# A change to a kernel

A Trainium2 kernel in raw Bass. Each change is traced through the code before it is run; then its result is given, and at the end why.

## The inputs

From the reference program:

~~~python
D_MODEL = 2048
BATCH = 1
SEQ = 256
DEPTH = 1
HEAD_DIM = 64
A_HEADS = 16
A_KV_HEADS = 4
A_WINDOW = 128
A_BLOCK = 128
B_HEADS = 8
B_BLOCK = 256
B_TOPK = 3
B_QCHUNK = 32
C_HEADS = 8
C_LATENT = 128
IDX_HEADS = 8
IDX_DIM = 32
C_TOPK_MAX = 256
C_QCHUNK = 128
REL_BUCKETS = 32
REL_MAX_DIST = 2048
N_ATTN_HEADS = A_HEADS + B_HEADS + C_HEADS
PEER_HEADS = 8
PEER_KEYS = 128
PEER_N = PEER_KEYS * PEER_KEYS
PEER_QDIM = 256
PEER_TOPK = 16
PEER_TCHUNK = 128
EPS = 1e-6
NEG = -1e30
IN_SPLITS = (A_HEADS * HEAD_DIM, A_KV_HEADS * HEAD_DIM, A_KV_HEADS * HEAD_DIM,
             B_HEADS * HEAD_DIM, B_HEADS * HEAD_DIM, B_HEADS * HEAD_DIM,
             C_HEADS * HEAD_DIM, C_LATENT, IDX_HEADS * IDX_DIM, IDX_DIM, IDX_HEADS,
             D_MODEL, D_MODEL, D_MODEL)
IN_COLS = sum(IN_SPLITS)
kernel_name = "hybrid_gated_swa_moba_dsa_peer"
_drawn_inputs = setup_inputs
def setup_inputs(seed: int = 0) -> dict:
    key = jax.random.key(seed)
    ks = jax.random.split(key, 18)
    def nrm(k, shape, scale):
        return jax.random.normal(k, shape, jnp.float32) * scale
    L = DEPTH
    return {
        "x": nrm(ks[0], (BATCH, SEQ, D_MODEL), 1.0),
        "rel_bias": nrm(ks[1], (REL_BUCKETS, N_ATTN_HEADS), 0.5),
        "g_mix": 1.0 + nrm(ks[2], (L, D_MODEL), 0.02),
        "w_in": nrm(ks[3], (L, D_MODEL, IN_COLS), D_MODEL ** -0.5),
        "a_sinks": nrm(ks[4], (L, A_HEADS), 0.5),
        "c_lat_gain": 1.0 + nrm(ks[5], (L, C_LATENT), 0.02),
        "c_w_uk": nrm(ks[6], (L, C_LATENT, C_HEADS, HEAD_DIM), C_LATENT ** -0.5),
        "c_w_uv": nrm(ks[7], (L, C_LATENT, C_HEADS, HEAD_DIM), C_LATENT ** -0.5),
        "w_br_a": nrm(ks[8], (L, A_HEADS * HEAD_DIM, D_MODEL), (A_HEADS * HEAD_DIM) ** -0.5),
        "w_br_b": nrm(ks[9], (L, B_HEADS * HEAD_DIM, D_MODEL), (B_HEADS * HEAD_DIM) ** -0.5),
        "w_br_c": nrm(ks[10], (L, C_HEADS * HEAD_DIM, D_MODEL), (C_HEADS * HEAD_DIM) ** -0.5),
        "w_out": nrm(ks[11], (L, D_MODEL, D_MODEL), D_MODEL ** -0.5),
        "g_ffn": 1.0 + nrm(ks[12], (L, D_MODEL), 0.02),
        "peer_w_q": nrm(ks[13], (L, D_MODEL, PEER_HEADS * PEER_QDIM), D_MODEL ** -0.5),
        "peer_sub_keys": nrm(ks[14], (L, PEER_HEADS, 2, PEER_KEYS, PEER_QDIM // 2), (PEER_QDIM // 2) ** -0.5),
        "peer_u": nrm(ks[15], (L, PEER_N, D_MODEL), D_MODEL ** -0.5),
        "peer_v": nrm(ks[16], (L, PEER_N, D_MODEL), 0.25),
        "g_final": 1.0 + nrm(ks[17], (D_MODEL,), 0.02),
    }
def setup_inputs(seed=0):
    import zlib
    import numpy as np
    out = dict(_drawn_inputs(seed))
    spreads = {}
    factors = {'a_sinks': 23.462, 'c_lat_gain': 5.347, 'g_ffn': 10.319, 'g_final': 7.969}
    for name, (base, spread) in spreads.items():
        noise = np.random.default_rng([zlib.crc32(name.encode()), seed]).standard_normal(out[name].shape)
        drawn = base * np.exp(spread * noise) if base else spread * noise
        out[name] = __import__('jax').numpy.asarray(drawn.astype(out[name].dtype))
    for name, factor in factors.items():
        out[name] = (out[name] * factor).astype(out[name].dtype)
    return out
~~~

## The kernel

This version passes the check below. Parts that the changes do not touch are left out, as marked.

~~~python
import math
from contextlib import ExitStack
import numpy as np
import concourse.bass as bass
from concourse import mybir
F32 = mybir.dt.float32
FR = mybir.dt.float32r
U32 = mybir.dt.uint32
ALU = mybir.AluOpType
ACT = mybir.ActivationFunctionType
AX = mybir.AxisListType
P = 128
T, D = 256, 2048
NT = T // P
# ... lines 15 to 21 left out
PH, PKEYS, PTOP = 8, 128, 16
EPS = 1e-6
NEG = -1e30
SCALE = HD ** -0.5
IDX_SCALE = (IDX_DIM ** -0.5) * (IDX_HEADS ** -0.5)
TAKEN = -3.0e38
# ... lines 28 to 40 left out
NRAW, NHL = 4, 2
FIRST_COLS = [CL, IK, IQ, IQ + P, KA, KA + P, VA, VA + P] + [KB + P * j for j in range(4)] + [VB + P * j for j in range(4)]
N_FIRST = len(FIRST_COLS)
PAIRS = 16
TURNED = [0, 6, 7, 12, 13, 14, 15]
WIDE = 512
NWIDE = D // WIDE
N_BR = N_FIRST + 4 * PAIRS
N_OUT = N_BR + NK
N_WQ = N_OUT + NK
LOOPS = {"a": (0, 4, QA), "b": (4, 2, QB), "c": (6, 2, QC)}
# ... lines 52 to 57 stand in the diff
W_INC = 48
RING = 4
NU = NT * PH
def bucket_onehots():
    d = 255 - np.arange(384)
    exact = BUCKETS // 2
    far = np.maximum(d, exact).astype(np.float32)
    large = exact + (np.log(far / np.float32(exact)) / np.float32(math.log(MAX_DIST / exact)) * np.float32(BUCKETS - exact)).astype(np.int32)
    bucket = np.where(d < exact, np.maximum(d, 0), np.minimum(large, BUCKETS - 1))
    out = np.zeros((BUCKETS + 1, 2, 384), np.float32)
    for n, keep in enumerate([(d >= 0) & (d < A_WINDOW), d >= 0]):
        out[np.where(keep, bucket, BUCKETS), n, np.arange(384)] = 1.0
    return out
def build(nc, x, rel_bias, g_mix, w_in, a_sinks, c_lat_gain, c_w_uk, c_w_uv, w_br_a, w_br_b, w_br_c,
# ... lines 72 to 75 left out
    def at(name, kib, shape, dt=F32):
        return nc.alloc_sbuf_tensor_at(name, shape, dt, offset=base + int(kib * K))
    def sem(name):
        return ctx.enter_context(nc.semaphore(name))
# ... lines 80 to 127 left out
    subk = at("subk", 0, [P, 2 * PH, P])
    ct = at("ct", 0, [P, PKEYS, T])
    h2T = at("h2T", 16, [P, NK, T])
    qp_st = at("qp_st", 32, [P, 2, T])
    subkT = at("subkT", 112, [P, 2 * PH, P])
    junk = at("junk", 120, [P, D])
    h2 = at("h2", 128, [P, NT, D])
    sc = at("sc", 144, [P, NU * 2 * PKEYS])
    u_ring = at("u_ring", 160, [P, RING, D])
    sc_w = at("sc_w", 192, [P, 2, PKEYS])
    sc_r = at("sc_r", 193, [P, 2, PKEYS])
    cand = at("cand", 194, [P, PTOP, PTOP])
    iota_i = at("iota_i", 194, [P, P], mybir.dt.int32)
    cand_r = at("cand_r", 195, [P, PTOP, PTOP])
    pick = at("pick", 196, [P, 2, PTOP, PTOP])
    idx_all = at("idx_all", 198, [P, NU * PTOP], U32)
    cw_all = at("cw_all", 199, [P, NU * PTOP])
    key_all = at("key_all", 200, [P, 2, NU * PTOP])
    tv = at("tv", 202.0625, [P, 2, PTOP])
    ti = at("ti", 202.1875, [P, 2, PTOP], U32)
    tif = at("tif", 202.3125, [P, 2, PTOP])
    ts = at("ts", 202.4375, [P, PTOP])
    tp = at("tp", 202.5, [P, PTOP], U32)
    thl = at("thl", 202.5625, [P, 2, PTOP], U32)
    thlf = at("thlf", 202.6875, [P, 2, PTOP])
    esel = at("esel", 202.8125, [P, 2, PTOP])
    eidx = at("eidx", 202.9375, [P, PTOP])
    texp = at("texp", 203, [P, PTOP])
    dots = at("dots", 203.0625, [P, 2, PTOP])
    gel = at("gel", 203.1875, [P, 2, PTOP])
# ... lines 158 to 163 stand in the diff
    one2 = at("one2", 148, [P, 2, GTOK, PKEYS])
    v_hi = at("v_hi", 128, [P, NHL, D], FR)
    v_lo = at("v_lo", 144, [P, NHL, D], FR)
    c_hi = at("c_hi", 192, [P, NHL, T], FR)
    c_lo = at("c_lo", 194, [P, NHL, T], FR)
    gfin = at("gfin", 196, [P, D])
    x1f = at("x1f", 0, [P, NT, D])
    outst = at("outst", 16, [P, NT, D])
    ps = ctx.enter_context(nc.psum_tensor("ps", [P, 8, 512], F32))
    J, S_BANK, O_BANK, T_BANK, PT_BANK = 0, 2, 4, 5, 6
# ... lines 174 to 217 left out
    sm_pass = sem("sm_pass")
# ... lines 219 to 233 left out
    m_lo = sem("m_lo")
    x1_in = sem("x1_in")
    x1_ok = sem("x1_ok")
    sk_in = sem("sk_in")
    sk_pe = sem("sk_pe")
    sk_ev = sem("sk_ev")
    h2_ok = sem("h2_ok")
    ht_pe = sem("ht_pe")
    ht_ev = sem("ht_ev")
    iota_ok = sem("iota_ok")
# ... lines 244 to 249 stand in the diff
    st_ok = sem("st_ok")
    u_in = [sem(f"u_in{i}") for i in range(RING)]
    dot_ok = sem("dot_ok")
    arg_ok = sem("arg_ok")
    th_ok = sem("th_ok")
    cw_ok = sem("cw_ok")
# ... lines 256 to 261 stand in the diff
    v_in = [sem(f"v_in{i}") for i in range(RING)]
    vh_ok = sem("vh_ok")
    vl_ok = sem("vl_ok")
    acc_ok = sem("acc_ok")
    fin_pe = sem("fin_pe")
    res_in = sem("res_in")
    sum_ok = sem("sum_ok")
    fin_in = sem("fin_in")
    o_ok = sem("o_ok")
    out_in = sem("out_in")
# ... lines 272 to 279 left out
    def span(start, size):
        return slice(start, start + size) if isinstance(start, int) else bass.ds(start, size)
    def wait(eng, s, value):
        if not isinstance(value, int) or value > 0:
            eng.wait_ge(s, value)
    def gate_on(eng, s, value, passed):
        if isinstance(value, int):
            return wait(eng, s, value)
        eng.wait_ge(s, value)
        eng.sem_inc(passed, 1)
    def attention_bodies(eng, body):
        for kind, (first, bodies, _) in LOOPS.items():
# ... lines 292 to 295 left out
            with eng.Fori(start, bodies) as i:
                body(kind, i, i + first)
    def peeled(eng, count, body):
        body(0)
        with eng.Fori(1, count) as i:
            body(i)
    def landed(n0, j):
        if isinstance(n0, int):
# ... lines 304 to 307 left out
    def _(sp):
        for t in range(NT):
            sp.dma_start(xin[:, t, :], x_v[:, t, :]).then_inc(x_in, 16)
        for n, c in enumerate(FIRST_COLS):
            wait(sp, lo_done, n - NRAW + 1)
            sp.dma_start(raw[:, n % NRAW], w_in_v[:, :, c:c + P]).then_inc(raw_in[n % NRAW], W_INC)
        def body(kind, i, b):
# ... lines 315 to 317 left out
            for j, c in enumerate(cols):
                sp.wait_ge(lo_done, 8 * b + (N_FIRST + j - NRAW + 1))
                sp.dma_start(raw[:, j % NRAW], w_in_v[:, :, span(c, P)]).then_inc(raw_in[j % NRAW], W_INC)
        attention_bodies(sp, body)
        def branch(i):
            for j in range(NRAW):
                sp.wait_ge(lo_done, NRAW * i + (N_BR + j - NRAW + 1))
                for v, k0, k1 in br_v:
                    sp.dma_start(raw[:, j, k0:k1], v[:, :, span(P * NRAW * i + P * j, P)]).then_inc(raw_in[j], W_INC // 3)
        peeled(sp, NK // NRAW, branch)
        def project(i):
            for j in range(NRAW):
                sp.wait_ge(lo_done, NRAW * i + (N_OUT + j - NRAW + 1))
                sp.dma_start(raw_wide[:, j], w_out_v[:, NRAW * j:NRAW * (j + 1), span(WIDE * i, WIDE)]).then_inc(raw_in[j], W_INC)
# ... lines 332 to 334 left out
        sp.dma_start(gffn[:, :], g_ffn.to_broadcast([P, D])).then_inc(x1_in, 16)
        sp.dma_start(subk[:, :, :], peer_sub_keys[0].rearrange("h s k d -> k (h s) d")).then_inc(sk_in, 16)
        with sp.Fori(1, NK // NRAW) as i:
# ... lines 338 to 343 left out
        with sp.Fori(1, NK // NRAW) as i:
# ... lines 345 to 348 left out
        def load_v(n, slot):
            sp.dma_start(u_ring[:, slot], v_blocks[n] if isinstance(n, int) else v_blocks[bass.ds(n, 1)].rearrange("b p d -> (b p) d")).then_inc(v_in[slot], 16)
        for j in range(RING):
            sp.wait_ge(dot_ok, NU * PTOP - RING + 1 + j)
            load_v(j, j)
        def stream(i0, i1):
            with sp.Fori(i0, i1) as i:
# ... lines 356 to 358 left out
        half = PKEYS // RING // 2
        stream(1, half)
        sp.wait_ge(vl_ok, RING * (half - 1))
        sp.dma_start(gfin[:, :], g_final.rearrange("(a d) -> a d", a=1).to_broadcast([P, D])).then_inc(fin_in, 16)
        sp.dma_start(x1f[:, :, :], x1_d).then_inc(res_in, 16)
        stream(half, PKEYS // RING)
# ... lines 365 to 369 left out
    def _(pool):
# ... lines 371 to 376 left out
        def mask_bias(g):
            pool.wait_ge(b_in[g % 2], 16 * (g // 2 + 1))
            pool.wait_ge(s_read, g)
            m1 = dsa_mask[:, 0:T].unsqueeze(1).to_broadcast([P, 2, T])
            m0 = dsa_mask[:, T:3 * P].unsqueeze(1).to_broadcast([P, 2, P])
            nc.gpsimd.tensor_tensor(cbias[:, :, 0:T], bias_st[:, g % 2], m1, ALU.add).then_inc(cb_ok, 1)
            nc.gpsimd.tensor_tensor(cbias[:, :, T:3 * P], bias_st[:, g % 2, :, P:T], m0, ALU.add).then_inc(cb_ok, 1)
# ... lines 384 to 402 left out
        def merge(i):
            for j in range(NRAW):
                m = NRAW * i + j
                wait(pool, m_lo, m - NRAW + 1)
                pool.wait_ge(m_mul, m + 1)
                nc.gpsimd.tensor_tensor(mtmp[:, j % 2, 0], mtmp[:, j % 2, 0], mtmp[:, j % 2, 1], ALU.add).then_inc(m_sum, 1)
                pool.wait_ge(m_sum, 2 * m + 1)
                nc.gpsimd.tensor_tensor(msum[:, j], mtmp[:, j % 2, 0], mtmp[:, j % 2, 2], ALU.add).then_inc(m_sum, 1)
# ... lines 411 to 413 left out
        def phase(c, par):
            pool.wait_ge(idx_ok, c + 1)
            nc.gpsimd.tensor_copy(stage_u[:, par], idx_all[:, span(PTOP * c, PTOP)]).then_inc(st_ok, 1)
            pool.wait_ge(st_ok, c + 1)
            for k in range(PTOP):
                gate_on(pool, dot_ok, PTOP * c + (k - RING + 1), g_pass)
                pool.indirect_dma_start(u_ring[:, k % RING], None, u_tab,
                                        bass.IndirectOffsetOnAxis(ap=stage_u[:, par, k:k + 1], axis=0)).then_inc(u_in[k % RING], 16)
        phase(0, 0)
        phase(1, 1)
        with pool.Fori(1, NU // 2) as i:
            for par in range(2):
                phase(2 * i + par, par)
    @block.scalar
    def _(act):
# ... lines 429 to 432 left out
        act.dma_start(sinkb[:, :], a_sinks.to_broadcast([P, A_HEADS])).then_inc(const_in, 16)
        act.dma_start(w_uk[:, :], c_w_uk[0].rearrange("c h d -> c (h d)")).then_inc(uk_in, 16)
        act.dma_start(w_uv[:, :], c_w_uv[0].rearrange("c h d -> c (h d)")).then_inc(uk_in, 16)
        def high(n0, j):
            wait(act, blk_done, n0 + (j - NHL + 1))
            act.wait_ge(raw_in[j % NRAW], landed(n0, j))
            nc.scalar.activation(w_hi[:, j % NHL], raw[:, j % NRAW], ACT.Copy).then_inc(hi_done, 1)
# ... lines 440 to 442 left out
        for t in range(NT):
            act.wait_ge(x_in, 16 * NT)
            wait(act, ssq_ok, t)
# ... lines 446 to 450 left out
        nc.scalar.activation(gains[:, :], ps[:, 6, 0:NK + 1], ACT.Copy).then_inc(pre_ev, 1)
        act.wait_ge(pre_pe, 3)
        nc.scalar.activation(bias_rows[:, 0], ps[0:16, 7, 0:384], ACT.Copy, scale=1.0 / SCALE).then_inc(pre_ev, 1)
        nc.scalar.activation(bias_rows[:, 1], ps[0:16, 1, 0:384], ACT.Copy, scale=1.0 / SCALE).then_inc(pre_ev, 1)
# ... lines 455 to 457 left out
        for k in range(NK):
            act.wait_ge(xt_pe, k + 1)
            nc.scalar.activation(act_hi[:, k], ps[:, 2 + k % 4, 0:T], ACT.Copy, scale=gains[:, k:k + 1]).then_inc(xt_hi, 1)
        high(0, 1)
        def turned(n):
# ... lines 463 to 465 left out
            if n == 0:
                nc.scalar.activation(clat[:, :, :], rows, ACT.Copy).then_inc(turn_ev, 1)
# ... lines 468 to 472 left out
            else:
                c = P * (n - 6) if n < 8 else V_B + P * (n - 12)
                nc.scalar.activation(vals[:, :, c:c + P], rows, ACT.Copy).then_inc(turn_ev, 1)
        for n in range(N_FIRST):
# ... lines 477 to 480 left out
            if n in TURNED:
                r = TURNED.index(n)
                wait(act, turn_pe, r - 1)
                nc.scalar.activation(turn_st[:, r % 2], bank[:, 0:T], ACT.Copy).then_inc(evac_done, 1)
            elif n == 1:
                nc.scalar.activation(ikwT[:, :], bank[:, 0:T], ACT.Copy)
                for g in range(4):
                    i = nc.scalar.activation(ikz[32 * g:32 * g + 32, g], bank[0:IDX_DIM, 0:T], ACT.Copy)
                i.then_inc(evac_done, 1)
            elif n < 4:
                nc.scalar.activation(iqT[:, n - 2], bank[:, 0:T], ACT.Copy).then_inc(evac_done, 1)
            elif n < 6:
                for half in range(2):
                    kv = 2 * (n - 4) + half
                    for dst in range(2):
                        i = nc.scalar.activation(kT[64 * dst:64 * dst + 64, T * kv:T * kv + T],
                                                 bank[64 * half:64 * half + 64, 0:T], ACT.Copy)
                i.then_inc(evac_done, 1)
            else:
                c = T * (KT_B + n - 8)
                nc.scalar.activation(kT[:, c:c + T], bank[:, 0:T], ACT.Copy).then_inc(evac_done, 1)
            if n - 1 in TURNED:
                turned(n - 1)
            if n == 3:
                act.wait_ge(ct_pe, 1)
                nc.scalar.activation(cT[:, :], ps[:, T_BANK, 0:T], ACT.Copy, scale=gains[:, NK:NK + 1]).then_inc(ct_ev, 1)
                act.wait_ge(ct_pe, 2)
                nc.scalar.activation(iw[:, :, :], ps[:, O_BANK, 0:T].rearrange("p (t c) -> p t c", t=NT)[:, :, IDX_DIM:IDX_DIM + IDX_HEADS],
                                     ACT.Copy).then_inc(ct_ev, 1)
            if n == 4:
                for j in range(2):
                    act.wait_ge(up_pe, j + 1)
                    c = T * (KT_C + 2 * j)
                    nc.scalar.activation(kT[:, c:c + 2 * T], ps[:, 6 + j, :], ACT.Copy).then_inc(up_ev, 1)
                for t in range(NT):
                    act.wait_ge(up_pe, 3 + t)
                    nc.scalar.activation(vals[:, t, V_C:V_COLS], ps[:, 4 + t, :], ACT.Copy).then_inc(up_ev, 1)
            if 5 <= n < 11:
                unit = n - 5
                act.wait_ge(lg_pe, unit + 1)
                wait(act, lg_use, unit - 1)
                nc.scalar.activation(relu_st[:, unit % 2], ps[:, S_BANK + unit % 2, :], ACT.Relu, scale=IDX_SCALE).then_inc(lg_ev, 1)
        turned(N_FIRST - 1)
        def body(kind, i, b):
            n0 = 8 * b + N_FIRST
            def gate(j):
                act.wait_ge(blk_done, n0 + (j + 1))
                nc.scalar.activation(gates[:, span(6 * T * b + T * (j - 2), T)], ps[:, J + j % 2, 0:T], ACT.Exp,
                                     scale=-1.0).then_inc(evac_done, 1)
            def queries(par):
                act.wait_ge(blk_done, n0 + (par + 1))
                wait(act, s_done, 2 * b + (par - 1))
                nc.scalar.activation(q_st[0:64, par, 0], ps[0:64, J + par, 0:T], ACT.Copy).then_inc(q_ready, 1)
                nc.scalar.activation(q_st[64:P, par, 1], ps[64:P, J + par, 0:T], ACT.Copy).then_inc(evac_done, 1)
            def exps(par):
                act.wait_ge(nm_ok, 2 * b + (par + 1))
                for hh in range(2):
                    for t in range(NT):
                        cols = slice(T, 3 * P) if t == 0 else slice(0, T)
                        ins = nc.scalar.activation(probs[:, par, hh, cols], probs[:, par, hh, cols], ACT.Exp,
                                                   bias=smax[:, par, 1, t, hh:hh + 1], accum_out=rsum[:, par, t, hh:hh + 1])
# ... lines 542 to 544 left out
            def probs_t(par):
                act.wait_ge(pt_done, 2 * b + (par + 1))
                wait(act, pv_done, 2 * b + par)
                nc.scalar.activation(pT[:, 0], ps[:, PT_BANK, 0:3 * P], ACT.Copy)
                nc.scalar.activation(pT[:, 1], ps[:, PT_BANK + 1, 0:3 * P], ACT.Copy).then_inc(pt_ev, 1)
            def outs_t(par):
                act.wait_ge(ot_done, 2 * b + (par + 1))
                nc.scalar.activation(yT[:, span(2 * T * b + T * par, T)], ps[:, T_BANK, 0:T], ACT.Copy).then_inc(y_ev, 1)
# ... lines 553 to 580 left out
        for c in range(4):
            nc.scalar.activation(act_hi[:, 4 * c:4 * c + 4], yT[:, 4 * T * c:4 * T * (c + 1)].rearrange("p (k t) -> p k t", t=T),
                                 ACT.Copy).then_inc(y_hi, 1)
        def merge(i):
            for j in range(NRAW):
# ... lines 586 to 588 left out
                nc.scalar.activation(mg_hi[:, span(T * m, T)], msum[:, j], ACT.Copy).then_inc(m_hi, 1)
        peeled(act, NK // NRAW, merge)
        with act.Fori(0, NK // NRAW - 1) as i:
# ... lines 592 to 595 left out
        for c in range(4):
            act.wait_ge(sk_pe, c + 1)
            nc.scalar.activation(subkT[:, 4 * c:4 * c + 4], ps[:, PT_BANK + c % 2, :].rearrange("p (m k) -> p m k", m=4),
                                 ACT.Copy).then_inc(sk_ev, 1)
        act.wait_ge(x1_ok, NWIDE)
        for t in range(NT):
            act.wait_ge(ssq_ok, 3 + t)
            nc.scalar.activation(junk[:, :], x1[:, t], ACT.Square, accum_out=stat[:, 3 + t, 0:1]).then_inc(ssq_ok, 1)
        for t in range(NT):
            root(3 + t, 1)
        for c in range(2 * NT * 2):
            t, kg = divmod(c, 4)
            act.wait_ge(ht_pe, c + 1)
            nc.scalar.activation(h2T[:, 4 * kg:4 * kg + 4, P * t:P * t + P], ps[:, 2 + c % 4, :].rearrange("p (k t) -> p k t", k=4),
                                 ACT.Copy).then_inc(ht_ev, 1)
# ... lines 611 to 616 stand in the diff
        sc_by_tile = sc[:, :].rearrange("p (t r) -> p t r", t=NT)
        for w in range(2 * PH):
            act.wait_ge(blk_done, N_WQ + w + 1)
            wait(act, s2_pe, w - 1)
            nc.scalar.activation(qp_st[:, w % 2], ps[:, J + w % 2, 0:T], ACT.Copy).then_inc(qp_ev, 1)
# ... lines 622 to 656 stand in the diff
            for par in range(2):
                matrices(2 * i + (GROUPS + par), par, 2 * GTOK * i + (GTOK * par + P))
        act.wait_ge(c_ev, NT * GROUPS)
        def high_v(i):
            for j in range(RING):
                act.wait_ge(v_in[j], 16 * i + 16)
                wait(act, acc_ok, RING * i + (j - NHL + 1))
                nc.scalar.activation(v_hi[:, j % NHL], u_ring[:, j], ACT.Copy)
                nc.scalar.activation(c_hi[:, j % NHL], ct[:, span(RING * i + j, 1)], ACT.Copy).then_inc(vh_ok, 1)
        peeled(act, PKEYS // RING, high_v)
# ... lines 667 to 671 left out
    def _(dve):
        def mean_root(q, cols, count):
            s = stat[:, q]
            dve.wait_ge(ssq_ok, q + 1)
            nc.vector.tensor_scalar(s[:, 2:2 + cols], s[:, 0:cols], 1.0 / count, EPS, ALU.mult, ALU.add).then_inc(ve_ok, 1)
            dve.wait_ge(rt_ok, q + 1)
            nc.vector.reciprocal(s[:, 6:6 + cols], s[:, 4:4 + cols])
            dve.drain()
            nc.vector.tensor_tensor(s[:, 4:4 + cols], s[:, 6:6 + cols], s[:, 6:6 + cols], ALU.mult)
            dve.drain()
            nc.vector.tensor_tensor(s[:, 4:4 + cols], s[:, 4:4 + cols], s[:, 2:2 + cols], ALU.mult)
            dve.drain()
            nc.vector.tensor_scalar(s[:, 4:4 + cols], s[:, 4:4 + cols], -0.5, 1.5, ALU.mult, ALU.add)
            dve.drain()
            nc.vector.tensor_tensor(s[:, 6:6 + cols], s[:, 6:6 + cols], s[:, 4:4 + cols], ALU.mult)
            dve.drain()
        def low(n0, j):
            dve.wait_ge(hi_done, n0 + (j + 1))
            nc.vector.tensor_tensor(w_lo[:, j % NHL], raw[:, j % NRAW], w_hi[:, j % NHL].bitcast(F32), ALU.subtract).then_inc(lo_done, 1)
# ... lines 691 to 693 left out
        for t in range(NT):
            mean_root(t, 1, D)
            nc.vector.tensor_scalar(xin[:, t], xin[:, t], stat[:, t, 6:7], None, ALU.mult).then_inc(xn_ok, 1)
        low(0, 0)
        for k in range(NK):
            dve.wait_ge(xt_hi, k + 1)
            nc.vector.scalar_tensor_tensor(out=act_lo[:, k], in0=ps[:, 2 + k % 4, 0:T], scalar=gains[:, k:k + 1],
                                           in1=act_hi[:, k].bitcast(F32), op0=ALU.mult, op1=ALU.subtract).then_inc(xt_lo, 1)
        low(0, 1)
        def add_logits(unit):
# ... lines 704 to 706 left out
            for m, h in enumerate(heads):
                src = relu_st[:, unit % 2, width * m:width * m + width]
                if h == 0:
                    last = nc.vector.tensor_scalar(part, src, iw[:, t, h:h + 1], None, ALU.mult)
                else:
                    last = nc.vector.scalar_tensor_tensor(out=part, in0=src, scalar=iw[:, t, h:h + 1], in1=part, op0=ALU.mult, op1=ALU.add)
                if m == len(heads) - 1:
                    last.then_inc(lg_use, 1)
                dve.drain()
        def take8(t):
            part = score[:, 0:T] if t else score[:, T:3 * P]
            nc.vector.max(top8[:, :], part)
            dve.drain()
            nc.vector.match_replace(part, top8[:, :], part, TAKEN)
            dve.drain()
        rounds = [(t, r) for r in range(C_TOPK // 8) for t in range(NT)]
        per_block = {11: rounds[0:3], 12: rounds[3:6], 13: rounds[6:9], 14: rounds[9:12], 15: rounds[12:16]}
        for n in range(N_FIRST):
            if n + 2 <= N_FIRST:
                low(0, n + 2)
            if n == 1:
                mean_root(2, 2, LATENT)
                for t in range(NT):
                    nc.vector.tensor_scalar(clat[:, t], clat[:, t], stat[:, 2, 6 + t:7 + t], None, ALU.mult).then_inc(cn_ok, 1)
# ... lines 731 to 740 left out
        nc.vector.tensor_scalar(dsa_mask[:, :], score[:, :], TAKEN / 2, NEG / SCALE, ALU.is_gt, ALU.mult).then_inc(mask_ok, 1)
        def body(kind, i, b):
            n0 = 8 * b + N_FIRST
            def softmax(par):
# ... lines 745 to 749 left out
                gate_on(dve, pt_done, 2 * b + (par - 1), sm_pass)
                for hh in range(2):
                    for t in range(NT):
                        cols = slice(0, T) if t else slice(T, 3 * P)
                        if kind == "c":
                            bias = cbias[:, hh, cols]
                        else:
                            bias = bias_st[:, par, hh] if t else bias_st[:, par, hh, P:T]
                        last = nc.vector.tensor_tensor_reduce(out=probs[:, par, hh, cols], in0=ps[:, S_BANK + hh, cols], in1=bias,
                                                              scale=SCALE, scalar=TAKEN, op0=ALU.add, op1=ALU.max,
                                                              accum_out=smax[:, par, 0, t, hh:hh + 1])
                last.then_inc(s_read, 1)
                dve.drain()
                if kind == "a":
                    sinks = sinkb[:, span(4 * b + 2 * par, 2)]
                    for t in range(NT):
                        nc.vector.tensor_tensor(smax[:, par, 0, t], smax[:, par, 0, t], sinks, ALU.max)
                    dve.drain()
                last = nc.vector.tensor_scalar(smax[:, par, 1], smax[:, par, 0], -1.0, None, ALU.mult)
                if kind == "a":
                    dve.drain()
                    for t in range(NT):
                        last = nc.vector.tensor_tensor(esink[:, par, t], smax[:, par, 1, t], sinks, ALU.add)
                last.then_inc(nm_ok, 1)
            def outputs(par):
                dve.wait_ge(e_done, 2 * b + (par + 1))
                if kind == "a":
                    nc.vector.tensor_tensor(rsum[:, par], rsum[:, par], esink[:, par], ALU.add)
                    dve.drain()
                nc.vector.reciprocal(rsum[:, par], rsum[:, par])
                dve.drain()
                dve.wait_ge(pv_done, 2 * b + (par + 1))
                wait(dve, ot_done, 2 * b + par)
                nc.vector.tensor_tensor(o_st[:, :, :].rearrange("p t (h d) -> p t h d", h=2),
                                        ps[:, O_BANK, 0:2 * P].rearrange("p (t h d) -> p t h d", t=NT, h=2),
                                        rsum[:, par].unsqueeze(3).to_broadcast([P, NT, 2, HD]), ALU.mult).then_inc(o_done, 1)
            def sigmoid(par):
                dve.wait_ge(evac_done, n0 + (5 + 3 * par))
                g = gates[:, span(6 * T * b + 3 * T * par, 3 * T)]
                nc.vector.tensor_scalar(g, g, 1.0, None, ALU.add)
                dve.drain()
                nc.vector.reciprocal(g, g)
# ... lines 792 to 807 left out
        for c in range(4):
            dve.wait_ge(y_hi, c + 1)
            nc.vector.tensor_tensor(act_lo[:, 4 * c:4 * c + 4], yT[:, 4 * T * c:4 * T * (c + 1)].rearrange("p (k t) -> p k t", t=T),
                                    act_hi[:, 4 * c:4 * c + 4].bitcast(F32), ALU.subtract).then_inc(y_lo, 1)
        def merge(i):
            for j in range(NRAW):
                m = NRAW * i + j
                dve.wait_ge(blk_done, m + (N_BR + 1))
                wait(dve, m_sum, 2 * m - 2)
                nc.vector.tensor_tensor(mtmp[:, j % 2, 0:2], ps[:, J + j % 2, :].rearrange("p (g t) -> p g t", g=2),
                                        gates[:, span(3 * T * m, 2 * T)].rearrange("p (g t) -> p g t", g=2), ALU.mult)
                nc.vector.tensor_tensor(mtmp[:, j % 2, 2], ps[:, S_BANK + j % 2, 0:T], gates[:, span(3 * T * m + 2 * T, T)],
                                        ALU.mult).then_inc(m_mul, 1)
                low(NRAW * i + N_BR, j + 2)
                dve.wait_ge(m_hi, m + 1)
                nc.vector.tensor_tensor(mg_lo[:, span(T * m, T)], msum[:, j], mg_hi[:, span(T * m, T)].bitcast(F32),
                                        ALU.subtract).then_inc(m_lo, 1)
        peeled(dve, NK // NRAW, merge)
        dve.wait_ge(x1_in, 32)
        for c in range(NWIDE):
            last_one = c == NWIDE - 1
            for j in range(2 if last_one else 3):
                low(NRAW * c + N_OUT, j + 2)
            dve.wait_ge(blk_done, NRAW * (c + 1) + N_OUT)
            cols = x1[:, :, WIDE * c:WIDE * (c + 1)]
            nc.vector.tensor_tensor(cols, cols, ps[:, 2 * (c % 2):2 * (c % 2) + 2, :], ALU.add).then_inc(x1_ok, 1)
            if not last_one:
                low(NRAW * c + N_OUT, 5)
        for t in range(NT):
            mean_root(3 + t, 1, D)
            nc.vector.scalar_tensor_tensor(out=h2[:, t], in0=x1[:, t], scalar=stat[:, 3 + t, 6:7], in1=gffn[:, :],
# ... lines 839 to 896 stand in the diff
                                           op0=ALU.mult, op1=ALU.add, accum_out=dots[:, par, k:k + 1]).then_inc(dot_ok, 1)
        def gelu_argument(u, par):
            d = dots[:, par]
            dve.drain()
            nc.vector.tensor_tensor(gel[:, 0], d, d, ALU.mult)
            dve.drain()
            nc.vector.tensor_scalar(gel[:, 0], gel[:, 0], 0.044715, 1.0, ALU.mult, ALU.add)
            dve.drain()
            nc.vector.tensor_tensor(gel[:, 0], gel[:, 0], d, ALU.mult).then_inc(arg_ok, 1)
        def coefficients(u, par):
            dve.wait_ge(th_ok, u + 1)
            nc.vector.scalar_tensor_tensor(out=coef[:, par], in0=gel[:, 1], scalar=1.0, in1=dots[:, par], op0=ALU.add, op1=ALU.mult)
# ... lines 909 to 917 stand in the diff
                                           ALU.is_equal, ALU.mult)
            if m == GTOK - 1:
                last.then_inc(oh_ok, 1)
        def phase(c, par, tile, top=True):
            first = isinstance(c, int) and c == 0
            for k in range(PTOP):
                if k == 0 and not first:
                    gelu_argument(c - 1, 1 - par)
# ... lines 926 to 948 stand in the diff
                phase(2 * i + par, par, 0)
        for c in (PH, PH + 1):
            phase(c, c % 2, 1)
        with dve.Fori(PH // 2 + 1, PH - 1) as i:
            for par in range(2):
                phase(2 * i + par, par, 1)
        phase(NU - 2, 0, 1)
        phase(NU - 1, 1, 1, top=False)
        gelu_argument(NU - 1, 1)
        coefficients(NU - 1, 1)
        dve.wait_ge(pk_ev, 2)
# ... lines 960 to 966 stand in the diff
                nc.vector.tensor_tensor(c_lo[:, j % NHL], ct[:, span(RING * i + j, 1)].rearrange("p a t -> p (a t)"),
                                        c_hi[:, j % NHL].bitcast(F32), ALU.subtract)
                nc.vector.tensor_tensor(v_lo[:, j % NHL], u_ring[:, j], v_hi[:, j % NHL].bitcast(F32), ALU.subtract).then_inc(vl_ok, 1)
        dve.wait_ge(res_in, 16)
        dve.wait_ge(fin_in, 16)
        for t in range(NT):
            dve.wait_ge(fin_pe, t + 1)
            nc.vector.tensor_tensor(x1f[:, t], x1f[:, t], ps[:, 4 * t:4 * t + 4, :].rearrange("p a b -> p (a b)"), ALU.add).then_inc(sum_ok, 1)
            mean_root(5 + t, 1, D)
            nc.vector.scalar_tensor_tensor(out=outst[:, t], in0=x1f[:, t], scalar=stat[:, 5 + t, 6:7], in1=gfin[:, :],
                                           op0=ALU.mult, op1=ALU.mult).then_inc(o_ok, 1)
    @block.tensor
    def _(pe):
# ... lines 980 to 997 left out
        for k in range(NK):
            wait(pe, xt_lo, k - 3)
# ... lines 1000 to 1004 left out
        def logits(unit):
            pe.wait_ge(evac_done, 4)
            wait(pe, lg_ev, unit - 1)
# ... lines 1008 to 1012 left out
        def turn(n):
            r = TURNED.index(n)
            pe.wait_ge(evac_done, n + 1)
            wait(pe, turn_ev, r - 1)
# ... lines 1017 to 1021 left out
        for n in range(N_FIRST):
            pe.wait_ge(lo_done, n + 1)
            wait(pe, evac_done, n - 1)
# ... lines 1025 to 1053 left out
        def body(kind, i, b):
# ... lines 1055 to 1059 left out
            def scores(par):
                pe.wait_ge(q_ready, 2 * b + (par + 1))
                pe.wait_ge(evac_done, n0 + (par + 1))
                wait(pe, s_read, 2 * b + par)
                key = T * i if kind == "a" else 2 * T * i + T * ((KT_B if kind == "b" else KT_C) + par)
                for hh in range(2):
                    nc.tensor.matmul(ps[:, S_BANK + hh, 0:T], q_st[:, par, hh, P:T], kT[:, span(key, T)], start=True, stop=True)
                    last = nc.tensor.matmul(ps[:, S_BANK + hh, T:3 * P], q_st[:, par, hh, 0:P], kT[:, span(key, P)], start=True, stop=True)
                last.then_inc(s_done, 1)
            def turn_probs(par):
                pe.wait_ge(e_done, 2 * b + (par + 1))
                wait(pe, pt_ev, 2 * b + par)
# ... lines 1072 to 1075 left out
            def values(par):
                pe.wait_ge(pt_ev, 2 * b + (par + 1))
                wait(pe, o_done, 2 * b + par)
                for hh in range(2):
                    col = HD * i if kind == "a" else 2 * P * i + ((V_B if kind == "b" else V_C) + P * par + HD * hh)
                    nc.tensor.matmul(ps[:, O_BANK, HD * hh:HD * hh + HD], pT[:, hh, T:3 * P], vals[:, 0, span(col, HD)], start=True, stop=True)
                    for s in range(NT):
                        last = nc.tensor.matmul(ps[:, O_BANK, P + HD * hh:P + HD * hh + HD], pT[:, hh, P * s:P * s + P],
                                                vals[:, s, span(col, HD)], start=(s == 0), stop=(s == NT - 1))
                last.then_inc(pv_done, 1)
            def turn_outs(par):
                pe.wait_ge(o_done, 2 * b + (par + 1))
                wait(pe, y_ev, 2 * b + par)
# ... lines 1089 to 1109 left out
        def merge(i):
            for j in range(NRAW):
                pe.wait_ge(lo_done, NRAW * i + (N_BR + j + 1))
                wait(pe, m_mul, NRAW * i + (j - 1))
                waits = None
                if isinstance(i, int) and j == 0:
# ... lines 1116 to 1122 left out
        for c in range(NWIDE):
            wait(pe, x1_ok, c - 1)
# ... lines 1125 to 1134 left out
        for c in range(4):
            wait(pe, sk_ev, c - 1)
# ... lines 1137 to 1139 left out
        for c in range(2 * NT * 2):
            t, kg = divmod(c, 4)
            pe.wait_ge(h2_ok, t + 1)
            wait(pe, ht_ev, c - 3)
# ... lines 1144 to 1150 left out
        def queries(i):
            for j in range(NRAW):
                w = NRAW * i + j
                pe.wait_ge(raw_in[j], landed(NRAW * i + N_WQ, j))
                wait(pe, qp_ev, NRAW * i + (j - 1))
# ... lines 1156 to 1159 left out
                wait(pe, s2_ev, NRAW * i + (j - 1))
                for t in range(NT):
                    last = nc.tensor.matmul(ps[:, S_BANK + j % 2, P * t:P * t + P], qp_st[:, j % 2, P * t:P * t + P],
                                            subkT[:, span(w, 1)], start=True, stop=True)
                last.then_inc(s2_pe, 1)
        peeled(pe, NK // NRAW, queries)
        pe.wait_ge(s2_ev, 2 * PH)
        def turn_picks(tile):
            pe.wait_ge(cw_ok, PH * (tile + 1))
            cols = slice(PICKS * tile, PICKS * (tile + 1))
# ... lines 1170 to 1191 stand in the diff
            for j in range(RING):
                pe.wait_ge(vl_ok, RING * i + (j + 1))
                for t in range(NT):
                    for c in range(4):
                        for m, (vp, cp) in enumerate(PRODUCTS):
                            last = nc.tensor.matmul(ps[:, 4 * t + c, :], c_parts[cp][:, j % NHL, P * t:P * t + P],
                                                    v_parts[vp][:, j % NHL, WIDE * c:WIDE * c + WIDE],
                                                    start=(first and j == 0 and m == 0), stop=(final and j == RING - 1 and m == 2))
                    if final and j == RING - 1:
                        last.then_inc(fin_pe, 1)
# ... lines 1202 to 1204 left out
        with pe.Fori(1, PKEYS // RING - 1) as i:
            add_block(i)
        add_block(PKEYS // RING - 1, final=True)
# ... lines 1208 to 1224 left out
~~~

## The check

Each version is built for the chip and then run in the instruction-level simulator with its race detector on. The run must end, and the outputs must be finite and agree with the reference within bounds. A version can fail by a data race, a semaphore race, a deadlock, NaN or inf, wrong values, a read of memory that it has not written, or a refusal by the build. The simulator fills memory that was never written with NaN and refuses most reads of bytes that still belong to an earlier tile. The race detector takes semaphore waits and drains, with what follows from them, as order. Queue order serves between TensorE's matmuls and transposes, except in the row-tile case below; on another engine it does not order a compute instruction's write after an earlier compute instruction's read, whatever the distance. It also counts as data races, when nothing orders them, two engines on one PSUM bank and 32-partition quadrant, reads included; two matmuls from different row tiles of one tiling mode into one bank and quadrant; and two Pool instructions in which different Q7 cores both read or both write the same 16 partitions, the cores being counted from each operand's start partition. A wait on an engine's compute instruction covers its earlier compute instructions. Most reads of SBUF or PSUM bytes last written under another tensor's name are refused, padding included.

## Change 1, to the kernel above

~~~diff
--- before.py
+++ after.py
@@ -52,6 +52,7 @@
 KT_B, KT_C = 4, 8
 V_B, V_C = A_KV * HD, A_KV * HD + B_HEADS * HD
 V_COLS = V_C + C_HEADS * HD
+PICK_STEPS = 13
 PICKS = PH * PTOP
 GTOK = 4
 GROUPS = P // GTOK
@@ -158,6 +159,7 @@
     coef = at("coef", 203.3125, [P, 2, PTOP])
     stage_u = at("stage_u", 203.4375, [P, 2, PTOP], U32)
     tsum = at("tsum", 203.75, [P, 8])
+    one_col = at("one_col", 203.875, [P, 1])
     pickT = at("pickT", 205.46875, [P, 3, P])
     iota_f = at("iota_f", 206.96875, [P, P])
     one1 = at("one1", 144, [P, 2, GTOK, PKEYS])
@@ -244,6 +246,7 @@
     qp_ev = sem("qp_ev")
     s2_pe = sem("s2_pe")
     s2_ev = sem("s2_ev")
+    sw_ok = sem("sw_ok")
     top_ok = sem("top_ok")
     ex_ok = sem("ex_ok")
     idx_ok = sem("idx_ok")
@@ -256,6 +259,8 @@
     x1_out = sem("x1_out")
     pk_pe = sem("pk_pe")
     pk_ev = sem("pk_ev")
+    ab_ok = sem("ab_ok")
+    o2_ok = sem("o2_ok")
     oh_ok = sem("oh_ok")
     c_pe = sem("c_pe")
     c_ev = sem("c_ev")
@@ -611,6 +616,11 @@
         def exps_of(u):
             act.wait_ge(top_ok, u + 1)
             nc.scalar.activation(texp[:, :], texp[:, :], ACT.Exp, accum_out=tsum[:, 0:1]).then_inc(ex_ok, 1)
+        def scores_of(u):
+            act.wait_ge(s2_ev, 2 * u + 2 if isinstance(u, int) and u < PH else 2 * PH)
+            wait(act, top_ok, u)
+            nc.scalar.activation(sc_w[:, :, :], sc[:, span(2 * PKEYS * u, 2 * PKEYS)].rearrange("p (s k) -> p s k", s=2),
+                                 ACT.Copy).then_inc(sw_ok, 1)
         def tanh_of(u):
             act.wait_ge(arg_ok, u + 1)
             nc.scalar.activation(gel[:, 1], gel[:, 0], ACT.Tanh, scale=math.sqrt(2.0 / math.pi)).then_inc(th_ok, 1)
@@ -622,35 +632,57 @@
             act.wait_ge(s2_pe, w + 1)
             nc.scalar.activation(sc_by_tile[:, :, PKEYS * w:PKEYS * w + PKEYS], ps[:, S_BANK + w % 2, 0:2 * PKEYS].rearrange("p (t k) -> p t k", t=NT),
                                  ACT.Copy).then_inc(s2_ev, 1)
-            if w in (1, 3):
-                exps_of(w // 2)
+            if w == 1:
+                scores_of(0)
+                exps_of(0)
+            if w == 3:
+                scores_of(1)
+            if w == 5:
+                exps_of(1)
+                scores_of(2)
             if w == 8:
                 tanh_of(0)
+            if w == 12:
                 exps_of(2)
         def picks_turned(tile):
             act.wait_ge(pk_pe, tile + 1)
             nc.scalar.activation(pickT[:, :, :], ps[:, 5, 0:3 * P].rearrange("p (a t) -> p a t", a=3), ACT.Copy).then_inc(pk_ev, 1)
+            act.wait_ge(pk_ev, tile + 1)
+        def one_hots(G, par, tok):
+            wait(act, c_pe, G - 1)
+            for m in range(GTOK):
+                last = nc.scalar.activation(one2[:, par, m], iota_f[:, :], ACT.Abs, scale=-1.0, bias=pickT[:, 1, span(tok + m, 1)])
+            last.then_inc(ab_ok, 1)
+            act.wait_ge(ab_ok, G + 1)
+            nc.scalar.activation(one2[:, par], one2[:, par], ACT.Relu, scale=-1.0, bias=one_col[:, :]).then_inc(o2_ok, 1)
         def matrices(G, par, tok):
             act.wait_ge(c_pe, G + 1)
             nc.scalar.activation(ct[:, :, span(tok, GTOK)], ps[:, 6 + par].rearrange("p (t i) -> p i t", t=GTOK), ACT.Copy).then_inc(c_ev, 1)
+        scores_of(3)
         with act.Fori(3, PH) as c:
             tanh_of(c - 2)
             exps_of(c)
+            scores_of(c + 1)
         tanh_of(PH - 2)
         exps_of(PH)
+        scores_of(PH + 1)
         act.wait_ge(x1_out, 16)
-        def phase(c):
+        def phase(c, picking=True, scoring=True):
             tanh_of(c - 1)
-            if not isinstance(c, int) or c < NU - 1:
-                exps_of(c + 1)
             if isinstance(c, int) and c == PH:
                 picks_turned(0)
             for q in range(4):
+                one_hots(GTOK * c + (q - GTOK * PH), q % 2, PTOP * c + (GTOK * q - PTOP * PH))
                 matrices(GTOK * c + (q - GTOK * PH), q % 2, PTOP * c + (GTOK * q - PTOP * PH))
+                if q == 1 and picking:
+                    exps_of(c + 1)
+                if q == 1 and scoring:
+                    scores_of(c + 2)
         phase(PH)
-        with act.Fori(PH + 1, NU - 1) as c:
+        with act.Fori(PH + 1, NU - 2) as c:
             phase(c)
-        phase(NU - 1)
+        phase(NU - 2, scoring=False)
+        phase(NU - 1, picking=False, scoring=False)
         tanh_of(NU - 1)
         picks_turned(1)
         with act.Fori(0, GROUPS // 2) as i:
@@ -839,58 +871,62 @@
                                            op0=ALU.mult, op1=ALU.mult).then_inc(h2_ok, 1)
         dve.wait_ge(iota_ok, 1)
         nc.vector.tensor_copy(iota_f[:, :], iota_i[:, :])
-        def pick_experts(u):
-            nc.vector.tensor_copy(sc_w[:, :, :], sc[:, span(2 * PKEYS * u, 2 * PKEYS)].rearrange("p (s k) -> p s k", s=2))
+        nc.vector.memset(one_col[:, :], 1.0)
+        def pick_step(u, step):
+            flat, flat_r = cand[:, :, :].rearrange("p a b -> p (a b)"), cand_r[:, :, :].rearrange("p a b -> p (a b)")
+            if step == 0:
+                gate_on(dve, sw_ok, u + 1, sm_pass)
             dve.drain()
-            for s in range(2):
-                nc.vector.max(tv[:, s, 0:8], sc_w[:, s])
-            dve.drain()
-            for s in range(2):
-                nc.vector.max_index(ti[:, s, 0:8], tv[:, s, 0:8], sc_w[:, s])
-                nc.vector.match_replace(sc_r[:, s], tv[:, s, 0:8], sc_w[:, s], TAKEN)
-            dve.drain()
-            for s in range(2):
-                nc.vector.max(tv[:, s, 8:16], sc_r[:, s])
-            dve.drain()
-            for s in range(2):
-                nc.vector.max_index(ti[:, s, 8:16], tv[:, s, 8:16], sc_r[:, s])
-            nc.vector.tensor_tensor(cand[:, :, :], tv[:, 0].unsqueeze(2).to_broadcast([P, PTOP, PTOP]),
-                                    tv[:, 1].unsqueeze(1).to_broadcast([P, PTOP, PTOP]), ALU.add)
-            dve.drain()
-            flat, flat_r = cand[:, :, :].rearrange("p a b -> p (a b)"), cand_r[:, :, :].rearrange("p a b -> p (a b)")
-            nc.vector.max(ts[:, 0:8], flat)
-            nc.vector.tensor_copy(tif[:, :, :], ti[:, :, :])
-            dve.drain()
-            nc.vector.max_index(tp[:, 0:8], ts[:, 0:8], flat)
-            nc.vector.match_replace(flat_r, ts[:, 0:8], flat, TAKEN)
-            dve.drain()
-            nc.vector.max(ts[:, 8:16], flat_r)
-            dve.drain()
-            nc.vector.max_index(tp[:, 8:16], ts[:, 8:16], flat_r)
-            nc.vector.tensor_scalar(texp[:, :], ts[:, :], ts[:, 0:1], None, ALU.subtract).then_inc(top_ok, 1)
-            dve.drain()
-            nc.vector.tensor_scalar(thl[:, 0], tp[:, :], 4, None, ALU.logical_shift_right)
-            nc.vector.tensor_scalar(thl[:, 1], tp[:, :], PTOP - 1, None, ALU.bitwise_and)
-            dve.drain()
-            nc.vector.tensor_copy(thlf[:, :, :], thl[:, :, :])
-            dve.drain()
-            for s in range(2):
-                nc.vector.tensor_tensor(pick[:, s], thlf[:, s].unsqueeze(2).to_broadcast([P, PTOP, PTOP]),
-                                        iota_f[:, 0:PTOP].unsqueeze(1).to_broadcast([P, PTOP, PTOP]), ALU.is_equal)
-            dve.drain()
-            for s in range(2):
-                nc.vector.tensor_tensor(pick[:, s], pick[:, s], tif[:, s].unsqueeze(1).to_broadcast([P, PTOP, PTOP]), ALU.mult)
-            dve.drain()
-            nc.vector.tensor_reduce(esel[:, :, :], pick[:, :, :, :], AX.X, ALU.add)
-            dve.drain()
-            nc.vector.tensor_copy(key_all[:, :, span(PTOP * u, PTOP)], esel[:, :, :])
-            nc.vector.scalar_tensor_tensor(out=eidx[:, :], in0=esel[:, 0], scalar=float(PKEYS), in1=esel[:, 1], op0=ALU.mult, op1=ALU.add)
-            dve.drain()
-            nc.vector.tensor_copy(idx_all[:, span(PTOP * u, PTOP)], eidx[:, :]).then_inc(idx_ok, 1)
-            dve.wait_ge(ex_ok, u + 1)
-            nc.vector.reciprocal(tsum[:, 1:2], tsum[:, 0:1])
-            dve.drain()
-            nc.vector.tensor_scalar(cw_all[:, span(PTOP * u, PTOP)], texp[:, :], tsum[:, 1:2], 0.5, ALU.mult, ALU.mult)
+            if step == 0:
+                for s in range(2):
+                    nc.vector.max(tv[:, s, 0:8], sc_w[:, s])
+            elif step == 1:
+                for s in range(2):
+                    nc.vector.max_index(ti[:, s, 0:8], tv[:, s, 0:8], sc_w[:, s])
+                    nc.vector.match_replace(sc_r[:, s], tv[:, s, 0:8], sc_w[:, s], TAKEN)
+            elif step == 2:
+                for s in range(2):
+                    nc.vector.max(tv[:, s, 8:16], sc_r[:, s])
+            elif step == 3:
+                for s in range(2):
+                    nc.vector.max_index(ti[:, s, 8:16], tv[:, s, 8:16], sc_r[:, s])
+                nc.vector.tensor_tensor(cand[:, :, :], tv[:, 0].unsqueeze(2).to_broadcast([P, PTOP, PTOP]),
+                                        tv[:, 1].unsqueeze(1).to_broadcast([P, PTOP, PTOP]), ALU.add)
+            elif step == 4:
+                nc.vector.max(ts[:, 0:8], flat)
+                nc.vector.tensor_copy(tif[:, :, :], ti[:, :, :])
+            elif step == 5:
+                nc.vector.max_index(tp[:, 0:8], ts[:, 0:8], flat)
+                nc.vector.match_replace(flat_r, ts[:, 0:8], flat, TAKEN)
+            elif step == 6:
+                nc.vector.max(ts[:, 8:16], flat_r)
+            elif step == 7:
+                nc.vector.max_index(tp[:, 8:16], ts[:, 8:16], flat_r)
+                nc.vector.tensor_scalar(texp[:, :], ts[:, :], ts[:, 0:1], None, ALU.subtract).then_inc(top_ok, 1)
+            elif step == 8:
+                nc.vector.tensor_scalar(thl[:, 0], tp[:, :], 4, None, ALU.logical_shift_right)
+                nc.vector.tensor_scalar(thl[:, 1], tp[:, :], PTOP - 1, None, ALU.bitwise_and)
+                dve.drain()
+                nc.vector.tensor_copy(thlf[:, :, :], thl[:, :, :])
+            elif step == 9:
+                for s in range(2):
+                    nc.vector.tensor_tensor(pick[:, s], thlf[:, s].unsqueeze(2).to_broadcast([P, PTOP, PTOP]),
+                                            iota_f[:, 0:PTOP].unsqueeze(1).to_broadcast([P, PTOP, PTOP]), ALU.is_equal)
+                dve.drain()
+                for s in range(2):
+                    nc.vector.tensor_tensor(pick[:, s], pick[:, s], tif[:, s].unsqueeze(1).to_broadcast([P, PTOP, PTOP]), ALU.mult)
+            elif step == 10:
+                nc.vector.tensor_reduce(esel[:, :, :], pick[:, :, :, :], AX.X, ALU.add)
+                dve.drain()
+                nc.vector.scalar_tensor_tensor(out=eidx[:, :], in0=esel[:, 0], scalar=float(PKEYS), in1=esel[:, 1], op0=ALU.mult, op1=ALU.add)
+                nc.vector.tensor_copy(key_all[:, :, span(PTOP * u, PTOP)], esel[:, :, :])
+                dve.drain()
+                nc.vector.tensor_copy(idx_all[:, span(PTOP * u, PTOP)], eidx[:, :]).then_inc(idx_ok, 1)
+            elif step == 11:
+                dve.wait_ge(ex_ok, u + 1)
+                nc.vector.reciprocal(tsum[:, 1:2], tsum[:, 0:1])
+            elif step == 12:
+                nc.vector.tensor_scalar(cw_all[:, span(PTOP * u, PTOP)], texp[:, :], tsum[:, 1:2], 0.5, ALU.mult, ALU.mult)
         def dot(u, par, tile, k):
             dve.wait_ge(u_in[k % RING], 16 * (PTOP // RING) * u + 16 * (k // RING + 1))
             nc.vector.tensor_tensor_reduce(out=u_ring[:, k % RING], in0=u_ring[:, k % RING], in1=h2[:, tile], scale=1.0, scalar=0.0,
@@ -909,9 +945,10 @@
             dve.drain()
             w = cw_all[:, span(PTOP * u, PTOP)]
             nc.vector.tensor_tensor(w, coef[:, par], w, ALU.mult).then_inc(cw_ok, 1)
-        def one_hot(G, par, tok, m):
+        def one_hot(G, par, tok, m, key2):
             if m == 0:
                 wait(dve, c_pe, G - 1)
+            if m == 0 and key2:
                 nc.vector.tensor_tensor(one2[:, par], iota_f[:, :].unsqueeze(1).to_broadcast([P, GTOK, P]),
                                         pickT[:, 1, span(tok, GTOK)].unsqueeze(2).to_broadcast([P, GTOK, P]), ALU.is_equal)
             last = nc.vector.tensor_scalar(one1[:, par, m], iota_f[:, :], pickT[:, 0, span(tok, 1)], pickT[:, 2, span(tok, 1)],
@@ -926,23 +963,18 @@
                 dot(c, par, tile, k)
                 if k == 0 and not first:
                     coefficients(c - 1, 1 - par)
-                if k == 0 and top:
-                    pick_experts(c + 1)
+                if k < PICK_STEPS and top:
+                    pick_step(c + 1, k)
                 if k == 0 and isinstance(c, int) and c == PH:
                     dve.wait_ge(pk_ev, 1)
                 if tile == 1:
                     q = k // GTOK
-                    one_hot(GTOK * c + (q - GTOK * PH), q % 2, PTOP * c + (k - PTOP * PH), k % GTOK)
-        dve.wait_ge(s2_ev, 2)
-        dve.drain()
-        pick_experts(0)
-        dve.wait_ge(s2_ev, 4)
+                    one_hot(GTOK * c + (q - GTOK * PH), q % 2, PTOP * c + (k - PTOP * PH), k % GTOK, False)
+        for step in range(PICK_STEPS):
+            pick_step(0, step)
         phase(0, 0, 0)
-        dve.wait_ge(s2_ev, 6)
         phase(1, 1, 0)
-        dve.wait_ge(s2_ev, 8)
         phase(2, 0, 0)
-        dve.wait_ge(s2_ev, 2 * PH)
         phase(3, 1, 0)
         with dve.Fori(2, PH // 2) as i:
             for par in range(2):
@@ -960,7 +992,7 @@
         with dve.Fori(0, GROUPS // 2) as i:
             for par in range(2):
                 for m in range(GTOK):
-                    one_hot(2 * i + (GROUPS + par), par, 2 * GTOK * i + (GTOK * par + m), m)
+                    one_hot(2 * i + (GROUPS + par), par, 2 * GTOK * i + (GTOK * par + m), m, True)
         with dve.Fori(0, PKEYS // RING) as i:
             for j in range(RING):
                 dve.wait_ge(vh_ok, RING * i + (j + 1))
@@ -1170,22 +1202,24 @@
             for m, src in enumerate((key_all[:, 0, cols], key_all[:, 1, cols], cw_all[:, cols])):
                 last = nc.tensor.transpose(ps[:, 5, P * m:P * m + P], src, ident[:, :])
             last.then_inc(pk_pe, 1)
-        def matrices(G, par):
+        def matrices(G, par, tile):
             pe.wait_ge(oh_ok, G + 1)
+            if tile == 0:
+                pe.wait_ge(o2_ok, G + 1)
             wait(pe, c_ev, G - 1)
             for m in range(GTOK):
                 last = nc.tensor.matmul(ps[:, 6 + par, PKEYS * m:PKEYS * m + PKEYS], one2[:, par, m], one1[:, par, m], start=True, stop=True)
             last.then_inc(c_pe, 1)
         turn_picks(0)
         for par in range(2):
-            matrices(par, par)
+            matrices(par, par, 0)
         with pe.Fori(1, GROUPS // 2) as i:
             for par in range(2):
-                matrices(2 * i + par, par)
+                matrices(2 * i + par, par, 0)
         turn_picks(1)
         with pe.Fori(GROUPS // 2, GROUPS) as i:
             for par in range(2):
-                matrices(2 * i + par, par)
+                matrices(2 * i + par, par, 1)
         pe.wait_ge(c_ev, NT * GROUPS)
         v_parts, c_parts = (v_hi, v_lo), (c_hi, c_lo)
         def add_block(i, first=False, final=False):
~~~

### Trace

1. Diff in order.
   - `PICK_STEPS = 13` is new.
   - `one_col` [P,1] is placed at 203.875 KiB.
   - Semaphores `sw_ok`, `ab_ok`, `o2_ok` are new.
   - ScalarE gains `scores_of` (sc to sc_w) and `one_hots` (pickT to one2). `exps_of` calls move, and phases 14 and 15 get flags.
   - VectorE memsets `one_col`. `pick_experts` becomes thirteen steps spread over k. Five `s2_ev` waits go, and `one_hot` gains `key2`.
   - TensorE `matrices` gains `tile` and a wait on `o2_ok`.

2. Space. `tsum` ends at 203.75 + 32 B = 203.78125, and `one_col` takes four bytes at 203.875. `pickT` starts at 205.46875, so no printed late tensor meets it except `gfin` (196 to 204). `gfin` is loaded after `vl_ok` reaches RING*(half-1). VectorE increments that after `vh_ok`, which ScalarE increments after all its one-hots, so that overwrite is ordered. The tensors of lines 80 to 127 are left out, so an earlier occupant of 203.875 cannot be excluded.

3. Is `one_col` written before ScalarE reads it? The memset precedes every `pick_step`. ScalarE reads it from phase 8 on, after `top_ok` 9 in `exps_of(PH)`, and a wait covers VectorE's earlier instructions. `iota_f` is covered in the same way.

4. Scores. Unit u in 0..7 uses columns 256u onward, that is w = 2u and 2u+1, so `s2_ev >= 2u+2` is exact. u=0 waits 2, u=1 waits 4 and u=2 waits 6, and these run at w=1, 3 and 5, after those increments. From `scores_of(4)` on the value is 16, reached at w=15. The self-wait on ScalarE orders its own write of `sc` before its read.

5. Can ScalarE overwrite `sc_w` while VectorE reads it? `scores_of(u)` waits `top_ok >= u`. Steps 0 and 1 of unit u-1 are the last `sc_w` readers, and `top_ok` comes at step 7. In return, `gate_on(dve, sw_ok, u + 1, sm_pass)` stands before step 0's drain and max. The first write at 192 KiB follows `ht_pe`, which follows both `h2_ok`, so VectorE's earlier reads there are behind it.

6. `sw_ok` count. Calls run u=0,1,2 in the w loop, 3 after it, then 4..8 for c=3..7, then 9. Phase 8 gives 10, phases 9..13 give 11..15, and phases 14 and 15 give none. That makes sixteen. The exponentials are 0,1,2, then 3..7, 8, and 9..15 from phases 8..14, also sixteen.

7. Deadlock in the first trips.
   - At w=1 ScalarE gives `sw_ok` 1 and waits `top_ok` 1; VectorE reaches step 7 and gives it. Step 11 then gets `ex_ok` 1.
   - At w=3 `sw_ok` becomes 2. At w=5 `exps_of(1)` needs `top_ok` 2, step 7 in phase 0, behind dots 0..7. Those need only `idx_ok` 1 and `dot_ok` for the ring.
   - `tanh_of(0)` at w=8 needs phase 1's `gelu_argument(0)`. Phase 0 finishes because `exps_of(1)` is already issued.
   - At w=12 `exps_of(2)` needs phase 1 step 7, fed by `sw_ok` 3 from w=5.

8. Middle trip c=8. ScalarE does `tanh_of(7)`, then `picks_turned(0)`, which needs `cw_ok` 8. VectorE gives that in `coefficients(7)` at k=0, before `pick_step(9,0)`. That step's `sw_ok` 10 came from `scores_of(PH + 1)`.
   `matrices` for q=1 needs `oh_ok` 2, given at k=7 after step 7, so `exps_of(9)` finds `top_ok` 10 attainable. VectorE first needs `ex_ok` 10 at k=11. `scores_of(10)` then gives `sw_ok` 11 for phase 9. No cycle forms.

9. Last trips. Phase 14 runs `exps_of(15)` and no score copy. Phase 15 has `top=False`, so no step waits on `sw_ok` 17. `tanh_of(15)` and `picks_turned(1)` then follow `gelu_argument(15)` and `cw_ok` 16.

10. Steps within a unit. Every step starts with a drain. Step 3's `cand` reads `tv` from steps 0 and 2; step 8 reads `tp` from steps 5 and 7 and drains before `thlf`; step 9 drains between compare and multiply. Step 10 drains before `eidx` and again before `idx_all`. Step 7 of the next unit writes `texp` after step 11 waited `ex_ok` and step 12 read it behind drains. Does the next exponential overwrite `tsum` too soon? It waits for the next `top_ok`, after step 11. The Trainium skill warns that VectorE's implicit flush does not protect a read-after-write; these explicit drains do.

11. One-hot arithmetic. Abs gives |key - i| for integers 0..127, and Relu of 1 - that gives exactly 1 or 0. The Trainium skill gives ScalarE `func(scale * in + bias)` with a [128,1] pointer bias and has abs and relu in every table set. Operands are all SBUF fp32. Token offset: c=8, q=0, m=0 gives 0; c=15, q=3, m=3 gives 240+12-128+3 = 127. This matches VectorE's k=15.

12. `one2` hazards. Relu reads after `ab_ok >= G+1`. Group G waits `c_pe >= G-1`, so G-2 on the same parity is consumed, and TensorE's `o2_ok` wait orders the earlier ScalarE writes. Does the first `one2` write (148 to 152 KiB) race with ScalarE's own reads of `sc` units 4..7? Queue order alone would not do, but `scores_of(7)` raises `sw_ok` 8, VectorE's pick of unit 7 follows, and ScalarE later waits `top_ok` 8 and 9. That closes it.

13. `one1` at 144 to 148 overwrites units 0..3, read now by ScalarE; VectorE waited `sw_ok` 4 long before phase 8. Units 8..15 lie at 152 to 160 and are untouched.

14. The second half. VectorE writes `one2` for G=32 after `c_pe` 31 and G=33 after 32, each behind TensorE's `o2_ok` waits. `oh_ok` alone then suffices. `o2_ok` ends at 32, and TensorE asks at most 32 for tile 0.

15. `pickT` is now read by its writer ScalarE: the added `act.wait_ge(pk_ev, tile + 1)` orders this. The second write waits `pk_pe` 2, which follows TensorE's `o2_ok` 32, so ScalarE's last pickT reads are complete.

16. The removed `s2_ev` waits guarded VectorE's reads of `sc`, and those reads are gone; `sw_ok` carries the order for the overlay. The remaining exposure is the early memset at 203.875 against a hidden earlier tensor, such as `gffn`, just read with no drain. The printed lines do not show that placement.

17. Weighing. No printed line yields a fault. The riskiest new access is ScalarE's write of `one2` over old scores, closed by the `top_ok` waits reached through `sw_ok`. The forecast is a pass, with some doubt left for the hidden occupant of `one_col`'s bytes.

Verdict before the run: it passes the check (chance of passing: 71 in 100).

### Result

The version passed the check.

## Why change 1 passed

A near version failed with a data race:

~~~text
RaceCondition: Single-core race (core 0)
READ(pickT_130) without proper synchronization with prior op WRITE(pickT_130) which is Activation instruction #488, but this READ is only synchronized with Activation instructions through #487.
Prior Instruction I-2289 : ACT Activation wait:S[pk_pe]>=1 out=[dt.float32@pickT_130_set:[[384, 128], [1, 384]]] in=[dt.float32@ps_set+2560:[[4096, 128], [1, 384]], 0, 1, 0] func=ActivationFunctionType.Copy  update:S[pk_ev]++1
[cut]
~~~

From that version to this one:

~~~diff
--- before.py
+++ after.py
@@ -648,4 +648,5 @@
             act.wait_ge(pk_pe, tile + 1)
             nc.scalar.activation(pickT[:, :, :], ps[:, 5, 0:3 * P].rearrange("p (a t) -> p a t", a=3), ACT.Copy).then_inc(pk_ev, 1)
+            act.wait_ge(pk_ev, tile + 1)
         def one_hots(G, par, tok):
             wait(act, c_pe, G - 1)
~~~

The place that could most easily break is `pickT`. Before the change only VectorE's `one_hot` read it, behind `dve.wait_ge(pk_ev, 1)`. Now ScalarE both writes it, in `picks_turned`, and reads it in `one_hots`, as the bias `pickT[:, 1, span(tok + m, 1)]` of the Abs activations. Writer and reader share one queue, and the only wait between them in `one_hots` is on `c_pe`, which for G=0 is `wait(act, c_pe, -1)` and emits nothing.

The line that keeps it right is `act.wait_ge(pk_ev, tile + 1)`, directly after the copy that increments `pk_ev`. The near version differs by that line alone. Its message names a READ of `pickT` against the WRITE by Activation instruction #488, the copy with `wait:S[pk_pe]>=1` and `update:S[pk_ev]++1`, so tile 0's turn. The reader's own instruction line is cut; it is likely the first Abs of `one_hots` for G=0.

The deciding rule comes from the message: issue after the write on the same engine does not synchronize the read; the reader was covered only through #487. The Trainium skill agrees in kind: it reports a ScalarE accumulator output read stale as the next operation's `scale` operand when no semaphore stood between. That measured pair is close, not identical; this pair on a chip was not run.

The trace in hindsight. The forecast was right. Step 15 decided it: it saw that `pickT` is "now read by its writer ScalarE" and closed that with the added `pk_ev` wait, exactly the line whose absence failed the near version. Step 17 ranked the `one2` write over old scores as riskier; that place is also ordered, through `sw_ok` and `top_ok`. Step 2, and the doubt in step 17, rested on left-out lines about who held the bytes at 203.875 KiB; the pass settles, for the simulator, that `one_col` meets no earlier tensor there unordered.

To carry over. When a change makes the engine that writes a buffer also read it, check for a wait that covers that write, or for an explicit drain, before the first read, since the waits of the former reader on another engine do not by themselves cover it.
